# A change to a kernel

A Trainium2 kernel in raw Bass. Each change is traced through the code before it is run; then its result is given, and at the end why.

## The inputs

From the reference program:

~~~python
D_MODEL = 1024
BATCH = 1
SEQ = 1024
DEPTH = 2
CHUNK = 64
N_EVEN = (DEPTH + 1) // 2
N_ODD = DEPTH // 2
RMS_EPS = 1e-6
L2_EPS = 1e-6
F32 = jnp.float32
BRANCH_WIDTH = D_MODEL // 2
MIX_WIDTH = 2 * BRANCH_WIDTH
GDN_HEAD_DIM = 128
GDN_HEADS = BRANCH_WIDTH // GDN_HEAD_DIM
GDN_CONV = 4
SWA_HEAD_DIM = 64
SWA_Q_HEADS = BRANCH_WIDTH // SWA_HEAD_DIM
SWA_KV_HEADS = SWA_Q_HEADS // 4
SWA_KV_WIDTH = SWA_KV_HEADS * SWA_HEAD_DIM
SWA_WINDOW = 128
SWA_WINDOW_CHUNKS = SWA_WINDOW // CHUNK
REL_BUCKETS = 32
REL_MAX_DIST = SWA_WINDOW
S5_GROUP = 16
S5_GROUPS = BRANCH_WIDTH // S5_GROUP
S5_STATE = 64
RWKV_HEAD_DIM = 64
RWKV_HEADS = BRANCH_WIDTH // RWKV_HEAD_DIM
RWKV_DECAY_LORA = 64
RWKV_A_LORA = 64
RWKV_GN_EPS = 64e-5
RWKV_SHIFT_WIDTH = 3 * BRANCH_WIDTH + RWKV_DECAY_LORA + RWKV_A_LORA
EVEN_SIZES = (3 * BRANCH_WIDTH, GDN_HEADS, GDN_HEADS, BRANCH_WIDTH, BRANCH_WIDTH, SWA_KV_WIDTH, SWA_KV_WIDTH, BRANCH_WIDTH)
EVEN_COLS = sum(EVEN_SIZES)
~~~

The reference program's inputs, by name, type and shape:

~~~text
x: float32 [1, 1024, 1024]
even_norm: float32 [1, 1024]
even_w_in: float32 [1, 1024, 3336]
gdn_conv_w: float32 [1, 4, 1536]
gdn_a_log: float32 [1, 4]
gdn_dt_bias: float32 [1, 4]
gdn_out_norm: float32 [1, 128]
swa_q_norm: float32 [1, 64]
swa_k_norm: float32 [1, 64]
swa_sinks: float32 [1, 8]
even_w_out: float32 [1, 1024, 1024]
rel_bias: float32 [32, 8]
odd_norm: float32 [1, 1024]
odd_w_in: float32 [1, 1024, 3200]
s5_lambda_re: float32 [1, 32, 64]
s5_lambda_im: float32 [1, 32, 64]
s5_log_step: float32 [1, 32]
s5_b_re: float32 [1, 32, 64, 16]
s5_b_im: float32 [1, 32, 64, 16]
s5_c_re: float32 [1, 32, 16, 64]
s5_c_im: float32 [1, 32, 16, 64]
s5_d: float32 [1, 512]
s5_w_glu: float32 [1, 512, 1024]
rwkv_mu: float32 [1, 1664]
rwkv_w0: float32 [1, 512]
rwkv_w2: float32 [1, 64, 512]
rwkv_a0: float32 [1, 512]
rwkv_a2: float32 [1, 64, 512]
rwkv_k_k: float32 [1, 512]
rwkv_k_a: float32 [1, 512]
rwkv_r_k: float32 [1, 8, 64]
rwkv_ln_w: float32 [1, 512]
rwkv_ln_b: float32 [1, 512]
odd_w_out: float32 [1, 1024, 1024]
~~~

## The kernel

This version passes the check below. Parts that the changes do not touch are left out, as marked.

~~~python
from contextlib import ExitStack
import math
import numpy as np
import concourse.bass as bass
from concourse import mybir
F32 = mybir.dt.float32
F32R = mybir.dt.float32r
I32 = mybir.dt.int32
ALU = mybir.AluOpType
ACT = mybir.ActivationFunctionType
AX = mybir.AxisListType.X
D, T, P = 1024, 1024, 128
KT = D // P
NT = T // P
W = D // 2
# ... lines 16 to 21 stand in the diff
ODD = dict(u=0, zc=W, r=2 * W, k=3 * W, v=4 * W, wa=5 * W, zd=5 * W + P)
ODD_COLS = 6 * W + P
# ... lines 24 to 27 left out
C_START = C_HOT + 192
C_SUM = C_START + 1024
C_SUM2 = C_SUM + 63
C_PARAM = C_SUM2 + 63
C_ROW = C_PARAM + 6
C_QUARTER = C_ROW + 32
# ... lines 34 to 57 left out
    for at, n, scale, eps in ((0, 8, 1, 64 * RMS_EPS), (8, 2, 1 / 64, RMS_EPS), (10, 4, 128, 128 * L2_EPS), (14, 4, 1, L2_EPS)):
# ... lines 59 to 77 left out
        self.ps = ctx.enter_context(nc.psum_tensor("banks", [P, 8, 512], F32))
    def sem(self, name, kept=False):
        handle = self.nc.alloc_semaphore(name=name)
        if not kept:
            self.taken.append(handle)
        return handle
    def done_sems(self, first, last):
        old, self.taken = self.taken[:first] + self.taken[last:], self.taken[first:last]
        return old
    def old_sems(self):
        old, self.taken = self.taken, []
        return old
    def clear(self, pool, old):
        for handle in old:
            pool.sem_clear(handle)
    def release(self, old):
        for handle in old:
            self.nc.release_semaphore(handle)
    def rounded(self, name, col, shape):
        t = self.nc.alloc_sbuf_tensor_at(name, [P, int(np.prod(shape))], F32R, offset=self.base + 4 * col)
        v = t[:, :]
        if len(shape) == 2:
            v = v.rearrange("p (a b) -> p a b", b=shape[1])
        return v
    def at(self, col, shape, rows=(0, P)):
        n = int(np.prod(shape))
        (lo, area), = [(lo, area) for lo, hi, area in self.areas if lo <= col and col + n <= hi]
        v = area[rows[0]:rows[1], col - lo:col - lo + n]
        if len(shape) == 1:
            return v
        names = "abcd"[:len(shape)]
        return v.rearrange(f"p ({' '.join(names)}) -> p {' '.join(names)}", **{x: s for x, s in zip(names[1:], shape[1:])})
A_CST = 0
A_TABLE = 2400
A_EARLY = 2592
A_MISC = 3200
A_BIG = 4224
A_F = [20608 + 4096 * i for i in range(7)]
A_T = 49280
GDN_INVERT = dict(blocks=A_F[3], lanes=A_F[3] + 1024, scratch=A_F[3] + 2048, corner=A_T + 3100)
# ... lines 118 to 121 left out
        self.eng, self.sem, self.n = eng, sem, 0
# ... lines 123 to 126 left out
def bc(ap, n):
    p, a = ap.shape
    return ap.rearrange("p (a o) -> p a o", o=1).to_broadcast([p, a, n])
# ... lines 130 to 133 left out
def norm_transpose(co, tag, src, gain, ahead, first=None, kept=None, stored=()):
# ... lines 135 to 147 left out
    gained, summed, squared, rooted, inverted, scaled, turned, gained_x, high, low_even, low_odd, one_hot = (
        co.sem(f"{tag}_{x}") for x in ("gain", "summed", "squared", "rooted", "inverted", "scaled", "turned", "gained_x", "high",
                                       "low_even", "low_odd", "one_hot"))
# ... lines 151 to 234 left out
        def _(pool):
            for n in range(0, 2 * NT, 2):
                pool.wait_ge(high, n + 1)
                nc.gpsimd.tensor_tensor(part(xl, n), tmp[n % 4], part(xh, n).bitcast(F32), ALU.subtract).then_inc(low_even, 1)
        @block.tensor
        def _(pe):
            for i in range(NT):
                pe.wait_ge(scaled, i + 1)
                for h in range(2):
                    n = 2 * i + h
                    if n >= 8:
                        pe.wait_ge(gained_x, n - 7)
                    for k in range(4):
                        last = nc.tensor.matmul(co.ps[:, n % 8, k * P:(k + 1) * P], ring[i % deep][:, (4 * h + k) * P:(4 * h + k + 1) * P],
                                                diagonal[i % 4], start=True, stop=True)
                    last.then_inc(turned, 1)
def weight_slot(co, n):
    return co.at(A_F[5] + 1024 * (n % 3), (KT, P))
def project_ahead(co, tag, w, blocks, small=None):
    co.weights_in = [co.sem(f"{tag}_w{i}") for i in range(3)]
    co.small_in = co.sem(f"{tag}_small_in")
    loads = [(weight_slot(co, n), w[:, blocks[n][0]:blocks[n][0] + P].rearrange("(k p) n -> p k n", p=P), co.weights_in[n]) for n in range(3)]
# ... lines 257 to 266 left out
def together(*programs):
    def of(name):
        mine = [program[name] for program in programs if name in program]
        def steps_of(eng):
            steps = [program(eng) for program in mine]
            due = [next(step, NEVER) for step in steps]
            while min(due, default=NEVER) < NEVER:
                i = due.index(min(due))
                yield due[i]
                due[i] = next(steps[i], NEVER)
        return steps_of
    return {name: of(name) for name in ("sync", "tensor", "gpsimd", "scalar", "vector")}
def side_by_side(co, *programs):
    of = lambda name: [program[name] for program in programs if name in program]
    with co.nc.Block() as block:
        @block.sync
        def _(sp):
            in_turn(sp, *of("sync"))
        @block.tensor
        def _(pe):
            in_turn(pe, *of("tensor"))
        @block.gpsimd
        def _(pool):
            in_turn(pool, *of("gpsimd"))
        @block.scalar
        def _(act):
            in_turn(act, *of("scalar"))
        @block.vector
        def _(dve):
            in_turn(dve, *of("vector"))
    for program in programs:
# ... lines 298 to 305 left out
def project(co, tag, w, blocks, conv_w=None, small=None, mu=None, also=None, beside=None, glu=None):
# ... lines 307 to 322 left out
    cw_in, high, low, multiplied, evacuated, convolved, tanhed, finished, pads, dch = (
        co.sem(f"{tag}_{x}") for x in ("cw_in", "high", "low", "multiplied", "evacuated", "convolved", "tanhed", "finished", "pads", "dch"))
# ... lines 325 to 334 left out
    for n, (_, kind, _) in enumerate(blocks):
# ... lines 336 to 346 left out
    banks = lambda b: co.ps[:, b:b + 2, :]
    co.u_spilled, co.finished, co.small_out = spilled, finished, small_out
    co.convolved = convolved
    tmp_of = lambda n: tmp[0 if n in glu_no else post_no.get(n, 0) % 2]
    with nc.Block() as block:
# ... lines 352 to 511 left out
        def _(dve):
# ... lines 513 to 522 left out
            for n, (col, kind, dst) in enumerate(blocks):
# ... lines 524 to 537 left out
                if n in post_no:
# ... lines 539 to 541 left out
                    if kind == "glu":
# ... lines 543 to 547 left out
                        nc.vector.scalar_tensor_tensor(y.rearrange("p (c j) -> p j c", j=SC8), a_, 0.25, t_.rearrange("p (j c) -> p j c", j=SC8),
                                                       ALU.mult, ALU.mult).then_inc(finished, 1)
                    else:
# ... lines 551 to 643 stand in the diff
    rows = slice(32 * b, 32 * b + 32)
    return nc.scalar.activation(dst[rows, first:first + 4, :], store[rows, first:first + 4, 32 * b:32 * b + 32], ACT.Copy)
def invert(co, tag, store, at, first_bank=0, four=False, pace=lambda t: t, paces={}, ready=None, free=None):
# ... lines 647 to 655 left out
    bank = lambda rows, i, s: co.ps[rows, i, :].rearrange("p (m s) -> p m s", s=s)
    pair = [(first_bank + 2 * h * four, first_bank + 2 * h * four + 1) for h in range(2)]
    of_group = lambda g: first_bank + g % (4 if four else 2)
    cleared, chain, x_ready, v_ready, zeroed, x_placed, v_placed, y_made, y_out, z_made, x10_out, z_out, yy_made, yy_out, zz_made, zz_out = (
        co.sem(f"{tag}_{x}") for x in ("cleared", "chain", "x_ready", "v_ready", "zeroed", "x_placed", "v_placed", "y_made", "y_out", "z_made",
                                       "x10_out", "z_out", "yy_made", "yy_out", "zz_made", "zz_out"))
# ... lines 662 to 807 left out
    def finished(eng):
        eng.wait_ge(zz_made, 4)
        eng.wait_ge(zz_out, 4)
    return dict(gpsimd=gpsimd, vector=vector, scalar=scalar, tensor=tensor, finished=finished, made=((zz_made, 4), (zz_out, 4)))
def gdn_invert(co):
    program = invert(co, "gi", co.at(A_F[4], (NT * HG, P)), GDN_INVERT, first_bank=4, four=True, paces=dict(
        gpsimd=lambda t: 16 if t < 30 else 21, vector=lambda t: 14 + t / 10.8 if t < 40 else 21 if t < 50 else 23,
        tensor=lambda t: 19.5 if t < 40 else 20.5 if t < 46 else 21.5 if t < 53 else 22.5, scalar=lambda t: 18 if t < 37 else 20 if t < 42 else 21 if t < 46 else 22), ready=(co.n_sliced, 16), free=(co.n_made, NT))
    finished = program.pop("finished")
    own = program["scalar"]
    def scalar(act):
# ... lines 819 to 825 stand in the diff
    own = slice(0, 2 * NT * HG)
    return nc.vector.tensor_tensor(out[own, :, :], rows[own, :].bitcast(F32).rearrange("p (o t) -> p o t", o=1).to_broadcast([2 * NT * HG, HG, P]),
                                   bc(co.at(A_CST + C_HEAD, (HG,), (0, 2 * NT * HG)), P), ALU.mult)
# ... lines 829 to 831 left out
def gdn_front(co, a_log, dt_bias):
    nc = co.nc
    k = co.at(A_F[1], (HG, T))
    N, Q, ROW = NT * HG, T // 4, 14
# ... lines 836 to 847 left out
    sq = [co.at(A_F[3] + 1024 * i, (T,)) for i in range(3)]
    rows = co.at(A_F[3] + 3072, (Q,))
    high, low = (co.rounded(f"k_rows_{n}", A_F[3] + 1024 * i, (T,)) for i, n in enumerate(("hi", "lo")))
    scale, eps = (co.at(A_CST + C_PARAM + i, (1,)) for i in range(2))
    own_quarter = co.at(A_CST + C_QUARTER, (4,))
    quarters = [(slice(32 * q, 32 * q + 32), slice(Q * q, Q * q + Q)) for q in range(4)]
# ... lines 854 to 858 left out
    bank = lambda b: co.ps[:, b, :].rearrange("p (h t) -> p h t", h=HG)
    loaded, on_act, on_dve, on_pe, squared, summed, rooted, inverted, high_r, low_r, spread, normed, cumulated, products, decayed, n_made, clipped, sliced, rowed, headed, dch = (
        co.sem(f"gdf_{x}") for x in ("loaded", "on_act", "on_dve", "on_pe", "squared", "summed", "rooted", "inverted", "high_r", "low_r", "spread", "normed",
                                     "cumulated", "products", "decayed", "n_made", "clipped", "sliced", "rowed", "headed", "dch"))
    co.n_sliced, co.n_made = sliced, n_made
    def sync(sp):
        yield 0
        sp.dma_start(dtb, dt_bias.rearrange("(o h) -> o h", o=1).to_broadcast([P, HG])).then_inc(loaded, 16)
        sp.dma_start(alog, a_log.rearrange("(o h) -> o h", o=1).to_broadcast([P, HG])).then_inc(loaded, 16)
# ... lines 868 to 889 left out
        nc.scalar.activation(part, part, ACT.Exp, scale=-1.0).then_inc(on_act, 1)
# ... lines 891 to 899 left out
        for q, (_, of) in enumerate(quarters):
# ... lines 901 to 964 left out
    def vector(dve):
# ... lines 966 to 991 left out
        for q, (_, of) in enumerate(quarters):
# ... lines 993 to 996 left out
        for n in range(HG):
            yield 8 + n // 2
            dve.wait_ge(spread, n + 1)
            v = k[:, n, :].rearrange("p (h t) -> p h t", h=2)
            nc.vector.tensor_tensor(v, v, co.ps[:, 4 + 2 * (n % 2):6 + 2 * (n % 2), :], ALU.mult).then_inc(normed, 1)
# ... lines 1002 to 1004 left out
        for c in range(NT):
            yield 10 + c // 2
            dve.wait_ge(decayed, c + 1)
            dve.wait_ge(products, c + 1)
# ... lines 1009 to 1015 stand in the diff
    rows_in = slice(0, 2 * NT * HG)
    n_st = co.at(A_F[4], (NT * HG, P))
    G = A_BIG + 2112
    qk_at, kt_at, bv_at = ([co.at(G + 1536 * i + 512 * j, (HG, P)) for i in range(2)] for j in range(3))
    decay, grow = ([co.at(G + 3072 + 1024 * j + 512 * i, (HG, P)) for i in range(2)] for j in range(2))
    VN, R, S = co.at(G + 5120, (HG, P)), co.at(A_BIG + 15552, (HG, P)), co.at(A_T + 3072, (HG, P))
    ident, upper = co.at(A_CST + C_ID, (P,)), co.at(A_CST + C_UT0, (P,))
    incl = upper.rearrange("p (o t) -> p o t", o=1).to_broadcast([P, HG, P])
    bank = lambda b: co.ps[:, b, :].rearrange("p (h t) -> p h t", h=HG)
# ... lines 1025 to 1030 left out
    pairs = lambda c: [(2 * c + pair, pair, (2 * pair, 2 * pair + 1)) for pair in range(2)]
# ... lines 1032 to 1043 left out
    def tensor(pe):
        for c in range(-1, NT):
            ct, nt = slice(c * P, (c + 1) * P), slice((c + 1) * P, (c + 2) * P)
            if c >= 0:
# ... lines 1048 to 1058 left out
                for n, pair, heads in pairs(c):
                    pe.wait_ge(resid, 2 * (n + 1))
                    for j, h in enumerate(heads):
                        last = nc.tensor.matmul(second_half(pair)[:, j, :], n_st[:, c * HG + h, :], R[:, h, :], start=True, stop=True)
                    last.then_inc(vn_made, 1)
            if c + 1 < NT:
# ... lines 1065 to 1070 stand in the diff
                for h in range(HG):
                    last = nc.tensor.transpose(bank(3)[:, h, :], k[:, h, nt], ident)
# ... lines 1073 to 1154 left out
    return dict(gpsimd=gpsimd, tensor=tensor, vector=vector, scalar=scalar)
def bias_beside(co, rel_bias, early):
# ... lines 1157 to 1160 left out
    co.skew = nc.dram_tensor("bias_by_query", (heads, 64 * 192), F32, kind="Internal").ap()
# ... lines 1162 to 1165 left out
        loads = early(sp)
# ... lines 1167 to 1178 left out
    def tensor(pe):
        yield 3
        pe.wait_ge(tabled, 16)
        nc.tensor.matmul(co.ps[0:heads, 7, 0:192], rb, co.at(A_CST + C_HOT, (192,), (0, 32)), start=True, stop=True).then_inc(hotted, 1)
    def vector(dve):
        yield 4
        dve.wait_ge(hotted, 1)
        nc.vector.tensor_copy(table, co.ps[0:heads, 7, 0:192]).then_inc(tabulated, 1)
    return dict(sync=sync, tensor=tensor, vector=vector)
def swa_views(co):
    kd = co.at(A_BIG + 8256, (2, T + 64))
    vw = co.at(A_BIG + 8256 + 2176, (16, P))
# ... lines 1191 to 1197 stand in the diff
    qb = co.at(A_F[3], (WB, T))
    sink, no_sink = co.at(A_MISC + 564, (WB,)), co.at(A_MISC + 696, (WB,))
    ident = co.at(A_CST + C_ID, (P,))
# ... lines 1201 to 1205 left out
    moved, padded, vw_turned, vout, doubled, biased, biases = (co.sem(f"swp_{x}") for x in ("moved", "padded", "turned", "vout", "doubled", "biased", "biases"))
    sunk = co.sem("swp_sunk")
    scored, added, maxed, inverted, powered, normed, turned, pt_out, mixed, gated, dch = (
        co.sem(f"swa_{x}") for x in ("scored", "added", "maxed", "inverted", "powered", "normed", "turned", "pt_out", "mixed", "gated", "dch"))
    banks = co.ps[:, 4:4 + C, :].rearrange("p c (h t) -> p (c h) t", h=WB)
    of_chunks = lambda x: x.rearrange("p (c h) -> p c h", c=C)
    per_chunk = lambda x: x.rearrange("p (o h) -> p o h", o=1).to_broadcast([P, C, WB])
# ... lines 1213 to 1222 stand in the diff
        for to, src, sem in ahead:
            sp.dma_start(to, src).then_inc(sem, 16)
    def gpsimd(pool):
        yield -10
# ... lines 1227 to 1244 stand in the diff
                    pe.wait_ge(pt_out, C * (n - 1) + c + 1)
                    for g in range(2):
                        for h in range(2):
                            at = 64 * (WB * c + 2 * g)
                            last = nc.tensor.matmul(co.ps[64 * h:64 * h + 64, 6 + (n - 1) % 2, at:at + P].rearrange("p (b t) -> p b t", b=2),
                                                    vw[:, C * (n - 1) + c, 64 * g:64 * g + 64], pt[(n - 1) % 2][:, WB * c + 2 * g:WB * c + 2 * g + 2, 64 * h:64 * h + 64],
# ... lines 1251 to 1257 stand in the diff
                    pe.wait_ge(padded, 2)
                    pe.wait_ge(doubled, 2)
# ... lines 1260 to 1263 left out
                for c in range(C):
                    for b in range(WB):
                        m = C * (n + 1) + c
                        for h in range(2):
                            own = slice(64 * h, 64 * h + 64)
                            last = nc.tensor.matmul(banks[own, WB * c + b, :], qb[own, b, 64 * m:64 * m + 64],
# ... lines 1270 to 1276 stand in the diff
                    for m in range(WB * c, WB * c + WB):
                        last = nc.tensor.transpose(banks[:, m, :], sc[n % 3][:, m, :], ident)
# ... lines 1279 to 1289 stand in the diff
        nc.vector.tensor_copy(bias0[:, :, 64:P], bias[:, :, 64:P]).then_inc(biases, 1)
# ... lines 1291 to 1307 stand in the diff
                    dve.wait_ge(turned, C * (n - 1))
                if n < 0:
                    nc.vector.tensor_tensor(sc[i][:, 0:WB, :], banks[:, 0:WB, :], bias0, ALU.add).then_inc(dch, 1)
                    link.n += 1
                    nc.vector.tensor_tensor(sc[i][:, WB:2 * WB, :], banks[:, WB:2 * WB, :], bias, ALU.add).then_inc(added, 1)
                    dve.wait_ge(dch, link.n)
                else:
                    nc.vector.tensor_tensor(sc[i].rearrange("p (c h) t -> p c (h t)", c=C), co.ps[:, 4:4 + C, :],
                                            bias.rearrange("p (o h) t -> p o (h t)", o=1).to_broadcast([P, C, WB * P]), ALU.add).then_inc(added, 1)
# ... lines 1317 to 1319 left out
                nc.vector.tensor_tensor(of_chunks(es[i]), per_chunk(sink), of_chunks(nm[i]), ALU.add).then_inc(maxed, 1)
    def scalar(act):
# ... lines 1322 to 1340 stand in the diff
                    act.wait_ge(turned, C * n + c + 1)
                    nc.scalar.activation(pt[n % 2][:, WB * c:WB * c + WB, :], banks[:, WB * c:WB * c + WB, :], ACT.Copy).then_inc(pt_out, 1)
    return dict(sync=sync, gpsimd=gpsimd, tensor=tensor, vector=vector, scalar=scalar)
NORM_PACES = dict(scalar=(0, 0.5, 4, 7), tensor=(3, 8, 10, 11), vector=(1, 2, 5, 7))
FINISH_PACES = dict(scalar=(0, 0, 1, 5, 8, 13), tensor=(0, 4, 7, 11, 13, 17), vector=(0, 0, 5.2, 7, 9, 15.5))
def delta_norm(co, x, gain, gate):
    nc = co.nc
    Q, N = T // 4, WB
    here = A_F[4]
# ... lines 1350 to 1368 stand in the diff
            nc.scalar.activation(high[:, of], rows, ACT.Copy, scale=own_quarter[:, q:q + 1]).then_inc(high_r, 1)
    def tensor(pe):
        yield 4
        for n in range(N):
            pe.wait_ge(squared, n + 1)
            for own, of in quarters:
                last = nc.tensor.matmul(co.ps[own, 6, 0:Q], co.at(A_CST + C_SUM + 31 - n, (32,)), sq[n][:, of], start=n == 0, stop=n == N - 1)
            last.then_inc(summed, 1)
        for n in range(N):
            yield 10.95 + 0.1 * n
            pe.wait_ge(low_r, 4)
            for h in range(2):
                if n >= 1:
                    pe.wait_ge(normed, 2 * n - 1 + h)
                hs = slice(512 * h, 512 * h + 512)
                spreader = co.hot_r[:, n:n + 1].to_broadcast([P, P])
                nc.tensor.matmul(co.ps[:, 6 + h, :], spreader, low[:, hs], start=True, stop=False)
                nc.tensor.matmul(co.ps[:, 6 + h, :], spreader, high[:, hs], start=False, stop=True).then_inc(spread, 1)
    def vector(dve):
        yield 3
# ... lines 1389 to 1394 stand in the diff
        yield 11
        dve.wait_ge(inverted, 1)
        for q, (_, of) in enumerate(quarters):
            dve.wait_ge(high_r, q + 1)
            nc.vector.scalar_tensor_tensor(low[:, of], rows, own_quarter[:, q:q + 1], high[:, of].bitcast(F32), ALU.mult, ALU.subtract).then_inc(low_r, 1)
        for n in range(2, N):
            dve.wait_ge(squared, n + 1)
            nc.vector.tensor_tensor(x[n], x[n], gate[n], ALU.mult).then_inc(gated, 1)
        yield 12
        for n in range(N):
            dve.wait_ge(gated, n + 1)
            for h in range(2):
                hs = slice(512 * h, 512 * h + 512)
                dve.wait_ge(spread, 2 * n + h + 1)
                nc.vector.scalar_tensor_tensor(x[n][:, hs], x[n][:, hs], gain, co.ps[:, 6 + h, :], ALU.mult, ALU.mult).then_inc(normed, 1)
    return dict(scalar=scalar, tensor=tensor, vector=vector), normed
def project_out(co, tag, w, mixed, hi_at, lo_at, res, dst, stored, paces, ready, freed, w_at, rows, early, fetched=False, fetch={}, keep=None, split=(), slots=range(KT)):
# ... lines 1412 to 1429 left out
    summed, squared, rooted, rated = (co.sem(f"{tag}_{x}") for x in ("summed", "squared", "rooted", "rated"))
# ... lines 1431 to 1500 left out
    def vector(dve):
# ... lines 1502 to 1508 left out
        for t in range(NT):
# ... lines 1510 to 1512 left out
            if keep and t < NT - 1:
# ... lines 1514 to 1516 left out
                nc.vector.reciprocal(rs[:, t:t + 1], sd[:, t:t + 1]).then_inc(rated, 1)
    return dict(sync=sync, scalar=scalar, tensor=tensor, vector=vector)
def start(co):
    nc = co.nc
    co.constants_in, co.identity_in, set_ = co.sem("constants"), co.sem("identity"), co.sem("epsilons")
    co.xt = [co.rounded(f"xt_{n}", A_BIG + 8192 * i, (KT, T)) for i, n in enumerate(("hi", "lo"))]
    co.w_parts = [[co.rounded(f"w_{n}{i}", A_F[5] + 3072 + 2048 * m + 1024 * i, (KT, P)) for i in range(2)] for m, n in enumerate(("hi", "lo"))]
    co.small_parts = co.rounded("wsmall_parts", A_EARLY, (KT, 16))
    co.chunk_r = co.rounded("one_chunk", A_MISC + 992, (NT,))
    co.gc_rows = co.rounded("gc_rows", A_MISC + 864, (P,))
    co.gc_by_head = co.rounded("gc_by_head", A_BIG + 7744, (HG, P))
    co.row_parts = [co.rounded(f"rows_{n}", A_T + 1024 * i, (T,)) for i, n in enumerate(("hi", "lo"))]
# ... lines 1529 to 1536 stand in the diff
            for eps, col in co.eps_at.items():
                nc.gpsimd.memset(co.at(col, (1,)), eps).then_inc(set_, 1)
def even_layer(co, a, cst, x, dst):
    nc = co.nc
    q, k, v, qb = ([co.at(A_F[i] + T * b, (T,)) for b in range(WB)] for i in range(4))
    za, zb = ([co.at(A_F[i] + T * b, (T,)) for b in range(WB)] for i in (5, 6))
    kb, vb = co.at(A_BIG + 1088, (T,)), co.at(A_BIG + 64, (T,))
# ... lines 1544 to 1546 left out
    zg = nc.dram_tensor("even_gates", (2 * WB, P, T), F32, kind="Internal").ap()
    blocks += [(EVEN["za"] + P * b, "gate", zg[b]) for b in range(WB)]
    blocks += [(EVEN["zb"] + P * b, "gate", zg[WB + b]) for b in range(WB)]
    kvb = nc.dram_tensor("even_keys", (2, P, T), F32, kind="Internal").ap()
# ... lines 1551 to 1553 left out
    qn, kn, on = (co.at(A_MISC + 560 + i, (1,)) for i in range(3))
    col = lambda ap: ap.rearrange("(p o) -> p o", o=1)
    gains_in = co.sem("gains_in")
    gains = [(qn[0:64], col(a["swa_q_norm"][0]), gains_in), (qn[64:128], col(a["swa_q_norm"][0]), gains_in),
             (kn[0:64], col(a["swa_k_norm"][0]), gains_in), (kn[64:128], col(a["swa_k_norm"][0]), gains_in),
# ... lines 1559 to 1570 stand in the diff
    normed, delta_normed = delta_norm(co, v, on, za)
    side_by_side(co, cleared, normed,
# ... lines 1573 to 1575 left out
    return dict(kept=kept, stored=[(out_stored[i], 16 * len(range(i, NT, 3))) for i in range(3)])
SG, SP, SCH, SC8 = 32, 64, 16, 8
NPAIR = SG // 2
# ... lines 1579 to 1602 left out
        self.before = [[whole[:, 0:2, :], whole[:, 2:4, :]], half]
# ... lines 1604 to 1620 left out
def s5_early(co, a):
    s = co.s5 = S5(co)
    co.s5_loaded, co.b_in, co.d_in = (co.sem(f"s5_{x}", kept=True) for x in ("loaded", "b_in", "d_in"))
    def sync(sp):
        yield 4
        sp.dma_start(s.lam_re, a["s5_lambda_re"][0].rearrange("(a g) p -> g p a", g=2)).then_inc(co.s5_loaded, 16)
        yield 6
        sp.dma_start(s.lam_im, a["s5_lambda_im"][0].rearrange("(a g) p -> g p a", g=2)).then_inc(co.s5_loaded, 16)
        for i, name in enumerate(("re", "im")):
            yield 14 + 2 * i
            sp.dma_start(s.braw[i], a[f"s5_b_{name}"][0].rearrange("(a g) p c -> (g p) a c", g=2)).then_inc(co.b_in, 16)
        yield 18
        for g in range(2):
            sp.dma_start(s.log_step[64 * g:64 * g + 64, :], a["s5_log_step"][0].rearrange("(o a g) -> g o a", o=1, g=2)[g].to_broadcast([64, NPAIR])).then_inc(co.s5_loaded, 16)
        sp.dma_start(s.dcol, a["s5_d"][0].rearrange("(b p) -> p b", p=P)).then_inc(co.d_in, 16)
    return sync
def s5_ahead(co, a):
    co.c_in = co.sem("s5_c_in")
# ... lines 1639 to 1647 left out
    co.r7_loads = 16 * len(ahead)
    (step_out, rates, grown, angles, turned_angles, c_turned, c_taken, bp_made, ck_made, bp_turned, bp_taken, zeroed, k_made, k_out, placed,
     fed, scanned, made, y_out, cubed, tanhed, gelu, high, low, dch, ahead_in) = (co.sem(f"s5_{x}") for x in (
         "step_out", "rates", "grown", "angles", "turned_angles", "c_turned", "c_taken", "bp_made", "ck_made", "bp_turned", "bp_taken",
         "zeroed", "k_made", "k_out", "placed", "fed", "scanned", "made", "y_out", "cubed", "tanhed", "gelu", "high", "low", "dch", "ahead_in"))
# ... lines 1653 to 2012 left out
def clearing(co, at=-2, done=None):
    old = co.old_sems() if done is None else co.done_sems(*done)
    def gpsimd(pool):
        yield at
        co.clear(pool, old)
    return dict(gpsimd=gpsimd, old=old)
# ... lines 2019 to 2260 left out
def r7_state(co, x, base, sems, ready=()):
# ... lines 2262 to 2266 left out
    R, SA = (co.at(A_T + 1536 + 256 * i, (2, P)) for i in range(2))
    S = co.at(A_T + 2048 + 256 * half, (2, P))
    zeroed, turned, tok_out, pairs_made, kept, rs, r_out, solved, sa_out, ys, y_out, grown, added, updated = sems.values()
    N = NT * half
    G = (NT - 1) * half
# ... lines 2272 to 2424 left out
    def sync(sp):
        yield base
        sp.wait_ge(*free)
        for half in range(2):
            x = R7(co, half)
            for j in range(2):
                sp.dma_start(x.zd[:, j, :], gates[WB + x.b0 + j]).then_inc(gates_in, 16)
        sp.wait_ge(gates_in, 16 * 4)
# ... lines 2433 to 2475 left out
    def scalar(act):
        if half:
            yield pace(4)
            act.wait_ge(centred, 1)
            nc.scalar.activation(sq, y, ACT.Square).then_inc(squared, 1)
        yield pace(7)
        act.wait_ge(summed, 1)
        nc.scalar.activation(rs, var, ACT.Sqrt, bias=co.at(co.eps_at[GN_EPS], (1,)), scale=1.0 / 64).then_inc(rooted, 1)
        for j in range(2):
            yield pace(12.4 + (2 if half else 4) * j)
            act.wait_ge(turned, j + 1)
            nc.scalar.activation(yt[j], co.ps[:, first_bank:first_bank + 2, :].rearrange("p h t -> p (h t)"), ACT.Identity, bias=c_("ln_b", j), scale=c_("ln_w", j)).then_inc(mapped, 1)
    def tensor(pe):
        for j in range(2):
            yield pace(10 + 2.5 * j if half else 10 + 5 * j)
            pe.wait_ge(normed, 1)
            if j:
                pe.wait_ge(mapped, 1)
            for c in range(NT):
                last = nc.tensor.transpose(co.ps[:, first_bank + c // 4, (c % 4) * P:(c % 4 + 1) * P], x.kk[:, j, c * P:(c + 1) * P], ident)
            last.then_inc(turned, 1)
    return dict(vector=vector, scalar=scalar, tensor=tensor)
def split_ahead(co, w, rows, mixed, mh, ml, wr, loads, loaded, base):
# ... lines 2499 to 2502 left out
    N = len(mixed)
    def sync(sp):
        yield base + 1
        for k, sem in enumerate(loaded):
            sp.dma_start(wr[k], w[rows[k]:rows[k] + P, :]).then_inc(sem, 16)
        for dst, src in loads:
            sp.dma_start(dst, src).then_inc(fetched, 16)
        sp.wait_ge(fetched, 16 * len(loads))
    def scalar(act):
        for k in range(N):
            yield base + 72.5 + 3 * k
            act.wait_ge(done, k + 1)
            nc.scalar.activation(mh[k], mixed[k], ACT.Copy).then_inc(high_m, 1)
            yield base + 74.5 + 3 * k
            act.wait_ge(loaded[k], 16)
            nc.scalar.activation(wh[:, k, :], wr[k], ACT.Copy).then_inc(high_w, 1)
    def vector(dve):
        for k in range(N):
            yield base + 73.2 + 3 * k
            dve.wait_ge(high_m, k + 1)
            nc.vector.tensor_tensor(ml[k], mixed[k], mh[k].bitcast(F32), ALU.subtract).then_inc(low_m, 1)
            yield base + 75 + 3 * k
            dve.wait_ge(high_w, k + 1)
            nc.vector.tensor_tensor(wl[:, k, :], wr[k], wh[:, k, :].bitcast(F32), ALU.subtract).then_inc(low_w, 1)
# ... lines 2527 to 2595 left out
~~~

## The check

Each version is built for the chip and then run in the instruction-level simulator with its race detector on. The run must end, and the outputs must be finite and agree with the reference within bounds. A version can fail by a data race, a semaphore race, a deadlock, NaN or inf, wrong values, a read of memory that it has not written, or a refusal by the build. The simulator fills memory that was never written with NaN and refuses most reads of bytes that still belong to an earlier tile.

## Change 1, to the kernel above

~~~diff
--- before.py
+++ after.py
@@ -16,6 +16,7 @@
 WB = W // P
 HG = 4
 RMS_EPS, L2_EPS, GN_EPS = 1e-6, 1e-6, 64e-5
+HEAD = W // HG
 EVEN = dict(q=0, k=W, v=2 * W, beta=3 * W, za=3 * W + 2 * HG, qb=4 * W + 2 * HG, kb=5 * W + 2 * HG,
             vb=5 * W + 2 * HG + P, zb=5 * W + 2 * HG + 2 * P)
 EVEN_COLS = 6 * W + 2 * HG + 2 * P
@@ -551,93 +552,87 @@
                         nc.vector.scalar_tensor_tensor(y, t_, 1.0, y, ALU.add, ALU.mult).then_inc(finished, 1)
                 aside.upto(n)
             aside.upto(NB)
-def norm_blocks(co, tag, items, params, fetch=(), ahead=(), late=None, expand=None):
+def swa_norms(co, queries, key, gains, loads, later):
     nc = co.nc
-    old = co.old_sems() if late is not None else []
     R, Q = 32, T // 4
+    items = [(x, gains[0]) for x in queries] + [(key, gains[1])]
+    N = len(items)
     sq = [co.at(A_T + 1024 * i, (T,)) for i in range(3)]
     rows = co.at(A_T + 2048, (Q,))
     high, low = co.row_parts
-    scale, eps = (co.at(A_CST + C_PARAM + 2 * params + i, (1,)) for i in range(2))
-    first_row = np.cumsum([0] + [P // item[1] for item in items]).tolist()
-    hot, pairs = co.hot_r, co.pairs_r
+    scale, eps = (co.at(A_CST + C_PARAM + i, (1,)) for i in range(2))
+    pairs = co.pairs_r
     own_quarter = co.at(A_CST + C_QUARTER, (4,))
     quarters = [(slice(R * q, R * q + R), slice(Q * q, Q * q + Q)) for q in range(4)]
-    N = len(items)
-    paired, squared, summed, rooted, inverted, high_r, low_r, spread, normed, gated, fetched = (co.sem(f"{tag}_{x}") for x in (
-        "paired", "squared", "summed", "rooted", "inverted", "high_r", "low_r", "spread", "normed", "gated", "fetched"))
-    late_in, expanded = co.sem(f"{tag}_late"), co.sem(f"{tag}_expanded")
+    paired, squared, summed, rooted, inverted, high_r, low_r, spread, normed, key_in, value_in, gates_in, other_in, expanded = (co.sem(f"eq_{x}") for x in (
+        "paired", "squared", "summed", "rooted", "inverted", "high_r", "low_r", "spread", "normed", "key_in", "value_in", "gates_in", "other_in", "expanded"))
     hs = [slice(512 * h, 512 * h + 512) for h in range(2)]
-    gates = [n for n, item in enumerate(items) if item[3] is not None]
-    with nc.Block() as block:
-        if fetch or ahead:
-            @block.sync
-            def _(sp):
-                for dst, src, sem in ahead:
-                    sp.dma_start(dst, src).then_inc(sem, 16)
-                if late is not None:
-                    sp.dma_start(*late).then_inc(late_in, 16)
-                for dst, src in fetch:
-                    sp.dma_start(dst, src).then_inc(fetched, 16)
-                if fetch:
-                    sp.wait_ge(fetched, 16 * len(fetch))
-        @block.scalar
-        def _(act):
-            for n, item in enumerate(items):
-                if n >= 3:
-                    act.wait_ge(summed, n - 2)
-                if late is not None and item[0] is late[0]:
-                    act.wait_ge(late_in, 16)
-                nc.scalar.activation(sq[n % 3], item[0], ACT.Square).then_inc(squared, 1)
-            act.wait_ge(summed, N)
-            nc.scalar.activation(rows, co.ps[:, 0, 0:Q], ACT.Sqrt, bias=eps, scale=scale).then_inc(rooted, 1)
-            act.wait_ge(inverted, 1)
-            for q, (_, of) in enumerate(quarters):
-                nc.scalar.activation(high[:, of], rows, ACT.Copy, scale=own_quarter[:, q:q + 1]).then_inc(high_r, 1)
-        @block.gpsimd
-        def _(pool):
-            for n in gates:
-                pool.wait_ge(squared, n + 1)
-                nc.gpsimd.tensor_tensor(items[n][0], items[n][0], items[n][3], ALU.mult).then_inc(gated, 1)
-            co.clear(pool, old)
-        @block.tensor
-        def _(pe):
-            for n, item in enumerate(items):
-                pe.wait_ge(squared, n + 1)
-                at = (C_SUM if item[1] == 128 else C_SUM2) + R - 1 - first_row[n]
-                for own, of in quarters:
-                    last = nc.tensor.matmul(co.ps[own, 0, 0:Q], co.at(A_CST + at, (R,)), sq[n % 3][:, of], start=n == 0, stop=n == N - 1)
-                last.then_inc(summed, 1)
-            pe.wait_ge(paired, 1)
-            pe.wait_ge(low_r, 4)
-            for n, item in enumerate(items):
-                if n >= 3:
-                    pe.wait_ge(normed, n - 2)
-                r = first_row[n]
-                for h in range(2):
-                    out = co.ps[:, 2 + 2 * (n % 3) + h, :]
-                    spreader = pairs[:, r // 2, :] if item[1] == 64 else hot[:, r:r + 1].to_broadcast([P, P])
-                    nc.tensor.matmul(out, spreader, low[:, hs[h]], start=True, stop=False)
-                    last = nc.tensor.matmul(out, spreader, high[:, hs[h]], start=False, stop=True)
-                last.then_inc(spread, 1)
-        @block.vector
-        def _(dve):
-            nc.vector.tensor_copy(pairs.rearrange("p i (m c) -> p (i m) c", c=64), bc(co.at(A_CST + C_ROW, (10,)), 64)).then_inc(paired, 1)
-            if expand is not None:
-                by_head_of(co, *expand).then_inc(expanded, 1)
-            dve.wait_ge(rooted, 1)
-            nc.vector.reciprocal(rows, rows).then_inc(inverted, 1)
-            dve.wait_ge(inverted, 1)
-            for q, (_, of) in enumerate(quarters):
-                dve.wait_ge(high_r, q + 1)
-                nc.vector.scalar_tensor_tensor(low[:, of], rows, own_quarter[:, q:q + 1], high[:, of].bitcast(F32), ALU.mult, ALU.subtract).then_inc(low_r, 1)
-            for n, (x, group, gain, gate) in enumerate(items):
-                dve.wait_ge(spread, n + 1)
-                if gate is not None:
-                    dve.wait_ge(gated, gates.index(n) + 1)
-                v = x.rearrange("p (h t) -> p h t", h=2)
-                nc.vector.scalar_tensor_tensor(v, v, gain, co.ps[:, 2 + 2 * (n % 3):4 + 2 * (n % 3), :], ALU.mult, ALU.mult).then_inc(normed, 1)
-    co.release(old)
+    order = [N - 1] + list(range(N - 1))
+    def sync(sp):
+        yield -30
+        sp.dma_start(*loads[0]).then_inc(key_in, 16)
+        sp.dma_start(*loads[1]).then_inc(value_in, 16)
+        for load in loads[2:]:
+            sp.dma_start(*load).then_inc(gates_in, 16)
+        for load in later:
+            sp.dma_start(*load).then_inc(other_in, 16)
+        yield 200
+        sp.wait_ge(gates_in, 16 * len(loads[2:]))
+        sp.wait_ge(other_in, 16 * len(later))
+    def scalar(act):
+        yield -30
+        for n, (x, _) in enumerate(items):
+            if n >= 3:
+                act.wait_ge(summed, n - 2)
+            if x is key:
+                act.wait_ge(key_in, 16)
+            nc.scalar.activation(sq[n % 3], x, ACT.Square).then_inc(squared, 1)
+        yield -4.5
+        act.wait_ge(summed, N)
+        nc.scalar.activation(rows, co.ps[:, 4, 0:Q], ACT.Sqrt, bias=eps, scale=scale).then_inc(rooted, 1)
+        yield -2.5
+        act.wait_ge(inverted, 1)
+        for q, (_, of) in enumerate(quarters):
+            nc.scalar.activation(high[:, of], rows, ACT.Copy, scale=own_quarter[:, q:q + 1]).then_inc(high_r, 1)
+    def tensor(pe):
+        yield -30
+        for n in range(N):
+            pe.wait_ge(squared, n + 1)
+            for own, of in quarters:
+                last = nc.tensor.matmul(co.ps[own, 4, 0:Q], co.at(A_CST + C_SUM2 + R - 1 - 2 * n, (R,)), sq[n % 3][:, of], start=n == 0, stop=n == N - 1)
+            last.then_inc(summed, 1)
+        for i, n in enumerate(order):
+            yield 0.5 + 1.2 * i
+            if i == 0:
+                pe.wait_ge(paired, 1)
+                pe.wait_ge(low_r, 4)
+            if i >= 2:
+                pe.wait_ge(normed, i - 1)
+            for h in range(2):
+                out = co.ps[:, 4 + 2 * (i % 2) + h, :]
+                nc.tensor.matmul(out, pairs[:, n, :], low[:, hs[h]], start=True, stop=False)
+                last = nc.tensor.matmul(out, pairs[:, n, :], high[:, hs[h]], start=False, stop=True)
+            last.then_inc(spread, 1)
+    def vector(dve):
+        yield -30
+        by_head_of(co, co.gc_by_head, co.gc_rows).then_inc(expanded, 1)
+        nc.vector.tensor_copy(pairs.rearrange("p i (m c) -> p (i m) c", c=64), bc(co.at(A_CST + C_ROW, (10,)), 64)).then_inc(paired, 1)
+        yield -3.5
+        dve.wait_ge(rooted, 1)
+        nc.vector.reciprocal(rows, rows).then_inc(inverted, 1)
+        yield -2
+        dve.wait_ge(inverted, 1)
+        for q, (_, of) in enumerate(quarters):
+            dve.wait_ge(high_r, q + 1)
+            nc.vector.scalar_tensor_tensor(low[:, of], rows, own_quarter[:, q:q + 1], high[:, of].bitcast(F32), ALU.mult, ALU.subtract).then_inc(low_r, 1)
+        for i, n in enumerate(order):
+            yield 1 + 1.2 * i
+            x, gain = items[n]
+            dve.wait_ge(spread, i + 1)
+            v = x.rearrange("p (h t) -> p h t", h=2)
+            nc.vector.scalar_tensor_tensor(v, v, gain, co.ps[:, 4 + 2 * (i % 2):6 + 2 * (i % 2), :], ALU.mult, ALU.mult).then_inc(normed, 1)
+    return dict(sync=sync, scalar=scalar, tensor=tensor, vector=vector, key_normed=(normed, 1), all_normed=(normed, N), value_in=(value_in, 16), gates_in=(gates_in, 16 * len(loads[2:])),
+                expanded=(expanded, 1))
 def strided(ap, at, *dims):
     return bass.AP(ap.tensor, ap.offset + at, [list(ap.ap[0])] + [list(d) for d in dims])
 def diagonal_blocks(nc, dst, store, first, b):
@@ -819,7 +814,12 @@
         yield from own(act)
         yield 23.5
         finished(act)
-    program["scalar"] = scalar
+    before = program["tensor"]
+    def tensor(pe):
+        yield 19.4
+        pe.wait_ge(co.q_kept, 1)
+        yield from before(pe)
+    program["scalar"], program["tensor"] = scalar, tensor
     return program
 def by_head_of(co, out, rows):
     nc = co.nc
@@ -1009,7 +1009,35 @@
             link(nc.vector.tensor_tensor(scored[c % 2], bank(6 + c % 2), decay[c % 2], ALU.mult))
             nc.vector.tensor_tensor(n_st[:, c * HG:(c + 1) * HG, :], scored[c % 2], strict, ALU.mult).then_inc(n_made, 1)
     return dict(sync=sync, scalar=scalar, tensor=tensor, vector=vector)
-def gdn_state(co):
+def q_sums(co):
+    nc = co.nc
+    q, Q, N = co.at(A_F[0], (HG, T)), T // 4, 2 * HG
+    sq = co.at(A_T + 3356, (T // 2,))
+    squared, summed, kept = (co.sem(f"gdq_{x}") for x in ("squared", "summed", "kept"))
+    def scalar(act):
+        for n in range(N):
+            h, t = n // 2, n % 2
+            yield 15 + 0.45 * n
+            act.wait_ge(co.finished, HG + h + 1)
+            if n:
+                act.wait_ge(summed, n)
+            nc.scalar.activation(sq, q[:, h, 512 * t:512 * t + 512], ACT.Square).then_inc(squared, 1)
+    def tensor(pe):
+        for n in range(N):
+            h, t = n // 2, n % 2
+            yield 15.4 + 0.45 * n
+            pe.wait_ge(squared, n + 1)
+            for i in range(2):
+                own = slice(32 * (2 * t + i), 32 * (2 * t + i) + 32)
+                last = nc.tensor.matmul(co.ps[own, 7, 0:Q], co.at(A_CST + C_SUM + 31 - h, (32,)), sq[:, Q * i:Q * i + Q], start=h == 0, stop=h == HG - 1)
+            last.then_inc(summed, 1)
+    def vector(dve):
+        yield 19.2
+        dve.wait_ge(summed, N)
+        nc.vector.tensor_copy(co.q_squares, co.ps[:, 7, 0:Q]).then_inc(kept, 1)
+    co.q_kept = kept
+    return dict(scalar=scalar, tensor=tensor, vector=vector)
+def gdn_state(co, expanded):
     nc = co.nc
     q, k, v = (co.at(A_F[i], (HG, T)) for i in range(3))
     beta, _, gc, _, ktl, egl, nbe = (co.at(at, (NT * HG,)) for at in gdn_views())
@@ -1065,6 +1093,8 @@
                 yield 10 * c + 4
                 if c >= 0:
                     pe.wait_ge(v_out, c + 1)
+                if c < 0:
+                    pe.wait_ge(*expanded)
                 nc.tensor.matmul(bank(2), co.chunk_r[rows_in, c + 1:c + 2].to_broadcast([2 * NT * HG, P]), co.gc_by_head[rows_in, :, :], start=True, stop=True).then_inc(cumulated, 1)
                 if c >= 0:
                     pe.wait_ge(qkd, c + 1)
@@ -1191,7 +1221,7 @@
     bias = co.at(A_BIG + 8256 + 2176 + 2048, (WB, P))
     bias0 = co.at(A_BIG + 8256 + 2176 + 2048 + 512, (WB, P))
     return kd, vw, bias, bias0
-def swa_attend(co, sinks, zb, ahead):
+def swa_attend(co, sinks, zb, ahead, norms, late):
     nc = co.nc
     kd, vw, bias, bias0 = swa_views(co)
     kb, vbp = co.at(A_BIG + 1088, (T,)), co.at(A_BIG, (T + 64,))
@@ -1213,10 +1243,11 @@
     def sync(sp):
         yield -9
         for h in range(2):
-            sp.dma_start(kd[64 * h:64 * h + 64, 1 - h, 64:], kb[64 - 64 * h:128 - 64 * h, :]).then_inc(moved, 16)
-        for h in range(2):
             slid = co.skew.rearrange("(b h) z -> h b z", h=2)[h][:, 63:63 + 64 * 191].rearrange("b (q x) -> q b x", x=191)
             sp.dma_start(bias[64 * h:64 * h + 64, :, :], slid[:, :, 0:P]).then_inc(biased, 16)
+        sp.wait_ge(*norms["key_normed"])
+        for h in range(2):
+            sp.dma_start(kd[64 * h:64 * h + 64, 1 - h, 64:], kb[64 - 64 * h:128 - 64 * h, :]).then_inc(moved, 16)
         sp.wait_ge(moved, 32)
         sp.wait_ge(biased, 32)
         sp.wait_ge(scored, steps)
@@ -1227,18 +1258,20 @@
         nc.gpsimd.memset(vbp[:, 0:64], 0.0).then_inc(padded, 1)
         nc.gpsimd.memset(kd[:, :, 0:64], 0.0).then_inc(padded, 1)
         for n in range(steps):
-            yield 10 * n + 2
+            yield late + 10 * n + 2
             pool.wait_ge(inverted, n + 1)
             nc.gpsimd.tensor_tensor(sc[n % 3], sc[n % 3], bc(sm[n % 3], P), ALU.mult).then_inc(normed, 1)
     def tensor(pe):
-        yield -9
+        yield late - 9
         pe.wait_ge(padded, 1)
+        pe.wait_ge(*norms["value_in"])
+        pe.wait_ge(*norms["all_normed"])
         for n in range(NC):
             last = nc.tensor.transpose(co.ps[:, 4 + n // 4, (n % 4) * P:(n % 4 + 1) * P], vbp[:, 64 * n:64 * n + P], ident)
         last.then_inc(vw_turned, 1)
         for n in range(-1, steps + 1):
             if n >= 1:
-                yield 10 * n + 1
+                yield late + 10 * n + 1
                 if n >= 3:
                     pe.wait_ge(gated, n - 2)
                 for c in range(C):
@@ -1251,7 +1284,7 @@
                                                     start=True, stop=True)
                 last.then_inc(mixed, 1)
             if n + 1 < steps:
-                yield 10 * n + (2 if n >= 0 else 8)
+                yield late + 10 * n + (2 if n >= 0 else 8)
                 if n < 0:
                     pe.wait_ge(vout, 1)
                     pe.wait_ge(moved, 32)
@@ -1270,7 +1303,7 @@
                                                     kd[own, b // 2, 64 * m:64 * m + P], start=True, stop=True)
                 last.then_inc(scored, 1)
             if 0 <= n < steps:
-                yield 10 * n + 6
+                yield late + 10 * n + 6
                 pe.wait_ge(normed, n + 1)
                 pe.wait_ge(added, min(n + 2, steps))
                 for c in range(C):
@@ -1279,11 +1312,12 @@
                     last.then_inc(turned, 1)
     def vector(dve):
         link = Chain(dve, dch)
-        yield -9
+        yield late - 9
+        dve.wait_ge(*norms["key_normed"])
         for h in range(2):
             nc.vector.tensor_copy(kd[64 * h:64 * h + 64, h, 64:], kb[64 * h:64 * h + 64, :]).then_inc(doubled, 1)
         nc.vector.memset(bias0[:, :, 0:64], NEG).then_inc(biases, 1)
-        yield -2.5
+        yield late - 2.5
         dve.wait_ge(sunk, 32)
         nc.vector.tensor_scalar(no_sink, sink, -1.0, None, ALU.mult).then_inc(biases, 1)
         dve.wait_ge(biased, 32)
@@ -1291,17 +1325,19 @@
         dve.wait_ge(biases, 3)
         for n in range(-1, steps + 1):
             if n >= 1:
-                yield 10 * n + 1
+                yield late + 10 * n + 1
                 dve.wait_ge(mixed, n)
+                if n == 1:
+                    dve.wait_ge(*norms["gates_in"])
                 z = zb[:, :, C * 64 * (n - 1):C * 64 * n].rearrange("p b (c t) -> p b c t", c=C)
                 nc.vector.tensor_tensor(z, z, co.ps[:, 6 + (n - 1) % 2, :].rearrange("p (c b t) -> p b c t", b=WB, c=C), ALU.mult).then_inc(gated, 1)
             if 0 <= n < steps:
-                yield 10 * n + 2
+                yield late + 10 * n + 2
                 dve.wait_ge(powered, C * WB * (n + 1) + n + 1)
                 link(nc.vector.tensor_tensor(sm[n % 3], sm[n % 3], es[n % 3], ALU.add))
                 nc.vector.reciprocal(sm[n % 3], sm[n % 3]).then_inc(inverted, 1)
             if n + 1 < steps:
-                yield 10 * n + (3 if n >= 0 else 8)
+                yield late + 10 * n + (3 if n >= 0 else 8)
                 i = (n + 1) % 3
                 dve.wait_ge(scored, n + 2)
                 if n >= 2:
@@ -1322,19 +1358,19 @@
         yield -10
         for h in range(2):
             act.dma_start(sink[64 * h:64 * h + 64, :], sinks.rearrange("(o b h) -> h o b", o=1, h=2)[h].to_broadcast([64, WB])).then_inc(sunk, 16)
-        yield -7
+        yield late - 7
         act.wait_ge(vw_turned, 1)
         nc.scalar.activation(vw.rearrange("p (b n) d -> p b (n d)", b=4), co.ps[:, 4:8, :], ACT.Copy).then_inc(vout, 1)
         for n in range(-1, steps):
             if n + 1 < steps:
-                yield 10 * n + (6 if n >= 0 else 8)
+                yield late + 10 * n + (6 if n >= 0 else 8)
                 i = (n + 1) % 3
                 act.wait_ge(maxed, n + 2)
                 nc.scalar.activation(es[i], es[i], ACT.Exp).then_inc(powered, 1)
                 for m in range(C * WB):
                     nc.scalar.activation(sc[i][:, m, :], sc[i][:, m, :], ACT.Exp, bias=nm[i][:, m:m + 1], accum_out=sm[i][:, m:m + 1]).then_inc(powered, 1)
             if n >= 0:
-                yield 10 * n + 7
+                yield late + 10 * n + 7
                 if n >= 2:
                     act.wait_ge(mixed, n - 1)
                 for c in range(C):
@@ -1350,19 +1386,18 @@
     sq = [co.at(here + 1024 * i, (T,)) for i in range(N)]
     high, low = (co.rounded(f"eo_rows_{n}", here + 2048 + 1024 * i, (T,)) for i, n in enumerate(("hi", "lo")))
     rows = co.at(here, (Q,))
-    scale, eps = (co.at(A_CST + C_PARAM + 2 + i, (1,)) for i in range(2))
     own_quarter = co.at(A_CST + C_QUARTER, (4,))
     quarters = [(slice(32 * q, 32 * q + 32), slice(Q * q, Q * q + Q)) for q in range(4)]
-    squared, summed, rooted, inverted, high_r, low_r, spread, gated = (
-        co.sem(f"eo_{n}") for n in ("squared", "summed", "rooted", "inverted", "high_r", "low_r", "spread", "gated"))
+    squared, summed, joined, rooted, inverted, high_r, low_r, spread, gated = (
+        co.sem(f"eo_{n}") for n in ("squared", "summed", "joined", "rooted", "inverted", "high_r", "low_r", "spread", "gated"))
     normed = co.sem("eo_normed")
     def scalar(act):
         yield 1
         for n in range(N):
             nc.scalar.activation(sq[n], x[n], ACT.Square).then_inc(squared, 1)
         yield 8
-        act.wait_ge(summed, N)
-        nc.scalar.activation(rows, co.ps[:, 6, 0:Q], ACT.Sqrt, bias=eps, scale=scale).then_inc(rooted, 1)
+        act.wait_ge(joined, 1)
+        nc.scalar.activation(rows, rows, ACT.Sqrt, bias=co.at(co.eps_at[HEAD * RMS_EPS * L2_EPS], (1,)), scale=1.0 / HEAD).then_inc(rooted, 1)
         yield 11
         act.wait_ge(inverted, 1)
         for q, (_, of) in enumerate(quarters):
@@ -1389,6 +1424,9 @@
         for n in range(2):
             dve.wait_ge(squared, n + 1)
             nc.vector.tensor_tensor(x[n], x[n], gate[n], ALU.mult).then_inc(gated, 1)
+        yield 7.5
+        dve.wait_ge(summed, N)
+        nc.vector.scalar_tensor_tensor(rows, co.q_squares, HEAD * HEAD * RMS_EPS, co.ps[:, 6, 0:Q], ALU.mult, ALU.add).then_inc(joined, 1)
         yield 9
         dve.wait_ge(rooted, 1)
         nc.vector.reciprocal(rows, rows).then_inc(inverted, 1)
@@ -1529,8 +1567,9 @@
     co.row_parts_big = [co.rounded(f"rows_big_{n}", A_BIG + 1024 * i, (T,)) for i, n in enumerate(("hi", "lo"))]
     co.two_pairs_r = co.rounded("two_pairs", A_T + 3632, (2, P))
     co.hot_r = co.rounded("one_hot", A_MISC + 832, (32,))
-    co.pairs_r = co.rounded("pairs", A_T + 3072, (5, P))
-    co.eps_at = {RMS_EPS: A_MISC + 568, GN_EPS: A_MISC + 569, 128 * L2_EPS: A_MISC + 570, 64 * RMS_EPS: A_MISC + 571}
+    co.pairs_r = co.rounded("pairs", A_BIG + 13504, (5, P))
+    co.q_squares = co.at(A_T + 3600, (T // 4,))
+    co.eps_at = {RMS_EPS: A_MISC + 568, GN_EPS: A_MISC + 569, 128 * L2_EPS: A_MISC + 570, 64 * RMS_EPS: A_MISC + 571, HEAD * RMS_EPS * L2_EPS: A_MISC + 572}
     with nc.Block() as block:
         @block.gpsimd
         def _(pool):
@@ -1559,12 +1598,12 @@
              (on, col(a["gdn_out_norm"][0]), gains_in)]
     norm_transpose(co, "en", x, a["even_norm"][0], project_ahead(co, "ep", a["even_w_in"][0], blocks, small) + gains, first=cst)
     project(co, "ep", a["even_w_in"][0], blocks, conv_w=a["gdn_conv_w"][0], small=small, also=(gains_in, 16 * len(gains)),
-            beside=together(bias_beside(co, a["rel_bias"], s5_early(co, a)), gdn_front(co, a["gdn_a_log"][0], a["gdn_dt_bias"][0]), gdn_invert(co)))
-    norm_blocks(co, "eq", [(x_, 64, qn, None) for x_ in qb] + [(kb, 64, kn, None)] + [(x_, 128, 1.0, None) for x_ in q], 0, late=(kb, kvb[0]), expand=(co.gc_by_head, co.gc_rows),
-                fetch=[(vb, kvb[1])] + [(zb[b], zg[WB + b]) for b in range(WB)] + [(za[b], zg[b]) for b in range(WB)])
+            beside=together(bias_beside(co, a["rel_bias"], s5_early(co, a)), gdn_front(co, a["gdn_a_log"][0], a["gdn_dt_bias"][0]), q_sums(co), gdn_invert(co)))
     w_in = [co.sem(f"eout_w{k}", kept=True) for k in range(3)]
     w_ahead = [(co.at(A_F[3] + 1024 * k, (D,)), a["even_w_out"][0][W + k * P:W + (k + 1) * P, :], sem) for k, sem in enumerate(w_in)]
-    side_by_side(co, swa_attend(co, a["swa_sinks"][0], co.at(A_F[6], (WB, T)), w_ahead), gdn_state(co))
+    cleared = clearing(co, at=-20)
+    norms = swa_norms(co, qb, kb, (qn, kn), [(kb, kvb[0]), (vb, kvb[1])] + [(zb[b], zg[WB + b]) for b in range(WB)], [(za[b], zg[b]) for b in range(WB)])
+    side_by_side(co, cleared, norms, swa_attend(co, a["swa_sinks"][0], co.at(A_F[6], (WB, T)), w_ahead, norms, 15), gdn_state(co, norms["expanded"]))
     kept = [co.at(A_F[4 if t < 4 else 3] + 1024 * (t % 4), (D,)) for t in range(NT)]
     out_stored = [co.sem(f"eout_stored{i}", kept=True) for i in range(3)]
     cleared = clearing(co, at=100)
~~~

### Trace

1. Hunks in order.
- Adds `HEAD` = 128.
- `norm_blocks` (own Block, banks 0 and 2 to 7) becomes `swa_norms`: paced programs on banks 4 to 7, sems `eq_*`, `order` = [4,0,1,2,3].
- `gdn_invert`: PE waits `q_kept` at 19.4.
- New `q_sums`: bank 7, `sq` at A_T+3356, result in `q_squares`.
- `gdn_state`: waits `expanded`.
- `swa_attend`: shifted by `late`=15, with new waits.
- `delta_norm`: adds `joined`, and takes a new epsilon.
- `start`: moves `pairs_r` to A_BIG+13504, adds `q_squares` at A_T+3600 and an epsilon at A_MISC+572.
- `even_layer`: q loses its norm, and norms, attention and state share one block.

2. Algebra. The old q was q/sqrt(128(s+e)), from the parameter rows `(10, 4, 128, 128 * L2_EPS)`. The state reads q linearly into v, and `delta_norm` then divides by an RMS. With raw q, the exact denominator is sqrt(ss/128 + r·128·(s+e)). The new code forms `q_squares * HEAD*HEAD*RMS_EPS + ps`, scales by `1.0 / HEAD` and adds `HEAD * RMS_EPS * L2_EPS`. That is ss/128 + 128·r·s + 128·r·e. The two are equal.

3. Row layout. In `q_sums`, n=0 (h=0,t=0) writes partitions 0:32 and 32:64 from columns 0:256 and 256:512. n=1 writes 64:96 and 96:128. n=7 (h=3,t=1) ends the last two groups. `C_SUM + 31 - h` puts head h on row h of each quarter, as `C_SUM + 31 - n` does in `delta_norm`. Each quadrant gets its own `start=h == 0`. The Trainium skill's PSUM page says a start clears only the bank and quadrants written, so four open groups in bank 7 do not disturb one another.

4. The single `sq`: ACT waits `summed` n before rewriting it, and PE waits `squared` n+1. `q_squares` spans 3600..3856 and overlaps `sq` at 3356..3868. Its writer waits `dve.wait_ge(summed, N)`, N=8, so the last read of `sq` is over. The inverse's `corner` starts at A_T+3100, 256 columns below `sq`; its length stands in lines left out.

5. Is bank 7 free at 15.4? `bias_beside` uses it at 3 and 4. The front's DVE reads bank 6+c%2, with c=7 at pace 13. `q_sums` has no wait on `n_made`. `finished` ≥ 5 may already hold by then, so that wait alone does not order the c=7 read. PE reaches 15.4 only among the projection's later blocks, whose operand and evacuation waits stand in lines left out. This stays open, though two paces lie between.

6. Could `q_kept` close a cycle? PE at 19.4 waits DVE at 19.2, which waits PE's eighth sum at 18.55, which waits ACT at 18.15. ACT's inversion part has pace 18 for t<37, before 18.15. If such a step waited for an inversion matmul, ACT would stall. PE's part begins at 19.5 for t<40, and ACT's next pace is 20. The printed ACT helper `diagonal_blocks` copies from `store`, SBUF only. So the pace-18 steps appear to need no PE result, though the body is left out.

7. Norm sums. Queries are n=0..3 and the key is n=4. `C_SUM2 + R - 1 - 2 * n` gives rows 0/1 up to 8/9. These match `pairs[:, n, :]` and parameter rows 0..7 and 8..9. `rows` lies over sq[2], and `high`/`low` over sq[0] and sq[1]. All are written after `summed` 5, so the squares are dead.

8. Spread. i=0 (key) uses banks 4,5 after `low_r` 4, which follows ACT's read of bank 4. i=1 uses 6,7. i=2 returns to 4,5 after `normed` 1. i=4 uses 4,5 after `normed` 3. `key_normed` = 1 is correct because the key goes first.

9. Waits by pace: PE -30, ACT -4.5, DVE -3.5, ACT -2.5, DVE -2, PE 0.5, DVE 1. The last norm is DVE 5.8. Attention's PE and DVE begin at 6. PE waits `all_normed` before transposing into banks 4 to 7, ACT copies them at 8, and scores start at 13 after `vout`. A middle trip n=3 has mixed at 46, scored at 47, turned at 51 and exp at 51. Every printed wait points to an equal or earlier pace, and ties put attention before state on each engine. No cycle appears.

10. Removed block boundary: what did it order? The kb load now has `key_in` for ACT, and the shifted copies wait `key_normed` on sync and DVE. vb has `value_in` before the transposes; its 64-column pad is the separate memset counted in `padded`. zb has `gates_in` 64 at n==1. za is first read in the next block, and sync waits `other_in` at 200. `gc_by_head` has `expanded` at c<0, and later chunks follow it on PE. On sync, the loads at -30 precede the swa wait for `scored`, so nothing is starved.

11. `pairs_r`: bias0 ends at A_BIG+13504, and pairs ends at 14144, below R at 15552. Whatever attention keeps there is written no earlier than its own scores at 13, after `all_normed`. The old place A_T+3072 would have met S, which now runs beside the norms. S ends at A_T+3584, under `q_squares` at 3600.

12. `delta_norm`: `rows` lies over sq[0] and is written after `summed` 4. ACT waits `joined`, and the reciprocal waits `rooted`. The operation has one PSUM input and one SBUF input, which is legal on VectorE. Unused rows hold zero plus 1.28e-10: finite, and multiplied by a zero in the one-hot.

13. A_MISC+572 is set by the loop over `co.eps_at.items()`, and its key is unique. Whether the small softmax tensors between 572 and 696 touch it is in lines left out.

14. Semaphores: `clearing(co, at=-20)` is built before `eq_*` and the later sems, so it clears only sems taken earlier, in a fresh block. More are live at once than before; the count cannot be formed from the printed lines. `finished`, `q_kept` and `n_sliced` are set before they are read.

15. Weighing. The algebra, rows, bank reuse and replaced waits all close. The riskiest access is PE's first write of bank 7 in `q_sums`, whose order behind DVE's read stays open; next come the lifetimes of A_MISC+572 and `q_squares`. For bank 4, `act.wait_ge(summed, N)` and `pe.wait_ge(low_r, 4)` close it. No printed line leads to a failure, so a pass is forecast.

Verdict before the run: it passes the check (chance of passing: 76 in 100).

### Result

The version passed the check.

## Why change 1 passed

A near version failed with a data race:

~~~text
PsumBankConflict: PSUM bank conflict (core 0): PE WRITE(banks) and the earlier DVE READ(banks) both use PSUM bank 7, partitions 96-127, and nothing orders them: the earlier instruction is DVE instruction #209 and engine PE is only synchronized with DVE instructions through #202.
Prior Instruction I-3020 : DVE TensorCopy wait:S[gdq_summed]>=8 out=[dt.float32@temporaries_52_set+3600:[[3888, 128], [1, 256]]] in=[dt.float32@banks_set+3584:[[4096, 128], [1, 256]]]  update:S[gdq_kept]++1
[cut]
~~~

From that version to this one:

~~~diff
--- before.py
+++ after.py
@@ -815,5 +815,10 @@
         yield 23.5
         finished(act)
-    program["scalar"] = scalar
+    before = program["tensor"]
+    def tensor(pe):
+        yield 19.4
+        pe.wait_ge(co.q_kept, 1)
+        yield from before(pe)
+    program["scalar"], program["tensor"] = scalar, tensor
     return program
 def by_head_of(co, out, rows):
@@ -1013,5 +1018,5 @@
         for n in range(N):
             h, t = n // 2, n % 2
-            yield 15 + 0.5 * n
+            yield 15 + 0.45 * n
             act.wait_ge(co.finished, HG + h + 1)
             if n:
@@ -1021,5 +1026,5 @@
         for n in range(N):
             h, t = n // 2, n % 2
-            yield 15.5 + 0.5 * n
+            yield 15.4 + 0.45 * n
             pe.wait_ge(squared, n + 1)
             for i in range(2):
@@ -1028,5 +1033,5 @@
             last.then_inc(summed, 1)
     def vector(dve):
-        yield 20.2
+        yield 19.2
         dve.wait_ge(summed, N)
         nc.vector.tensor_copy(co.q_squares, co.ps[:, 7, 0:Q]).then_inc(kept, 1)
~~~

The weak place is the handover of bank 7 inside the projection's side programs. `q_sums` gathers its sums in `co.ps[own, 7, 0:Q]` and DVE copies them to `co.q_squares`. The inversion has `first_bank=4, four=True`, so its matmuls take banks 4 to 7.

The near version's message names I-3020, the DVE copy waiting `gdq_summed>=8`, as the earlier reader of bank 7. PE was synchronized with DVE only through #202, while the copy is #209. The PE write is not named; it is likely an inversion matmul, paced from 19.5, while the copy stood at 20.2.

Here PE passes `pe.wait_ge(co.q_kept, 1)` before `yield from before(pe)`, and the copy increments `kept`. That completion orders every inversion matmul behind the read. The earlier paces put the sums ahead of the gate: ACT's last square at 18.15, PE's last sums at 18.55, the copy at 19.2, the wait at 19.4. Whether the gate with the old paces would stall was not run.

The rule comes from the message: one bank and quadrant, two engines, no order. The Trainium skill's PSUM page agrees, and says such a collision is a hardware error with wrong data on the chip.

The trace in hindsight. Step 6 handled the deciding line, but only as a possible cycle. No step says that `q_kept` protects the DVE read of bank 7 from the inversion's writes, and step 15 ranks the first write of bank 7 as riskiest.

Step 9 is false in "Every printed wait points to an equal or earlier pace": sync waits `key_normed` and then `scored` in its step at -9, while DVE raises the first at pace 1 and PE raises the second from pace 13 on. The loads at -30 and the bias loads precede both waits, and the shifted key copies precede the wait for `scored`, so both are harmless.

Steps 4, 5, 6, 13 and 14 leaned on left-out lines, and step 6 guessed at the inversion's ACT work without checking its DVE paces. The pass settles those doubts for the simulator: the `corner` overlap, the order after the c=7 read, the stall, A_MISC+572 and the semaphore count.

To carry over. When a side program borrows a PSUM bank that another program on the same PE queue writes later, look for a PE wait on the completion of the last read of that bank, and check that everything this reader needs is issued ahead of the wait. Paces on different engines order nothing.
